# A change to a kernel

A Trainium2 kernel in Tile for eight cores. Each change is traced through the code before it is run; then its result is given, and at the end why.

## The inputs

From the reference program:

~~~python
D_MODEL = 1024
BATCH = 1
SEQ = 1024
DEPTH = 1
D_CONV = D_MODEL
CONV_WIDTH = 3
N_HEADS = 16
HEAD_DIM = 64
D_ATTN = N_HEADS * HEAD_DIM
ATTN_PATTERNS = ((128, 1), (512, 4), (2048, 16))
QB = 128
IN_COLS = 4 * D_CONV + 4 * D_ATTN + 2 * D_MODEL
EPS = 1e-6
kernel_name = "hybrid_gated_shortconv_dilated_alibi_attn"
_drawn_inputs = setup_float32
def setup_float32(seed: int = 0) -> dict:
    key = jax.random.key(0)
    ks = jax.random.split(key, 10)
    f32 = jnp.float32
    x = jax.random.normal(ks[0], (BATCH, SEQ, D_MODEL), f32)
    norm_g = 1.0 + 0.02 * jax.random.normal(ks[1], (DEPTH, D_MODEL), f32)
    w_in = jax.random.normal(ks[2], (DEPTH, D_MODEL, IN_COLS), f32) * D_MODEL ** -0.5
    b_merge = 0.01 * jax.random.normal(ks[3], (DEPTH, 2 * D_MODEL), f32)
    conv_w = jax.random.normal(ks[4], (DEPTH, CONV_WIDTH, D_CONV), f32) * CONV_WIDTH ** -0.5
    w_out_conv = jax.random.normal(ks[5], (DEPTH, D_CONV, D_MODEL), f32) * D_CONV ** -0.5
    w_out_attn = jax.random.normal(ks[6], (DEPTH, D_ATTN, D_MODEL), f32) * D_ATTN ** -0.5
    w_o = jax.random.normal(ks[7], (DEPTH, D_MODEL, D_MODEL), f32) * D_MODEL ** -0.5
    final_g = 1.0 + 0.02 * jax.random.normal(ks[8], (D_MODEL,), f32)
    return {"x": x, "norm_g": norm_g, "w_in": w_in, "b_merge": b_merge,
            "conv_w": conv_w, "w_out_conv": w_out_conv, "w_out_attn": w_out_attn,
            "w_o": w_o, "final_g": final_g}
def setup_float32(seed=0):
    import zlib
    import numpy as np
    out = dict(_drawn_inputs(seed))
    spreads = {}
    factors = {'norm_g': 3.994, 'b_merge': 29.547, 'final_g': 8.952}
    for name, (base, spread) in spreads.items():
        noise = np.random.default_rng([zlib.crc32(name.encode()), seed]).standard_normal(out[name].shape)
        drawn = base * np.exp(spread * noise) if base else spread * noise
        out[name] = __import__('jax').numpy.asarray(drawn.astype(out[name].dtype))
    for name, factor in factors.items():
        out[name] = (out[name] * factor).astype(out[name].dtype)
    return out
def setup_inputs():
    return {k: jnp.asarray(v).astype(jnp.bfloat16) for k, v in setup_float32(0).items()}
~~~

## The kernel

This version passes the check below. Lines that stand in the diff are not repeated here, as marked.

~~~python
import numpy as np
import concourse.bass as bass
from concourse import mybir
from concourse.libnrt import PhysicalAddress
from concourse.replica_groups import get_dma_mask_from_physical
AF = mybir.ActivationFunctionType
ALU = mybir.AluOpType
BF = mybir.dt.bfloat16
F32 = mybir.dt.float32
G8 = [list(range(8))]
EPS = 1e-6
NEG = -1.0e30
# ... lines 13 to 18 stand in the diff
    q = np.arange(128)[:, None]
    j = np.arange(1024)[None, :]
    delta = q + 896 - j
    c = np.zeros(delta.shape, np.int64)
    for window, d in ((128, 1), (512, 4), (2048, 16)):
        c += (delta >= 0) & (delta % d == 0) & (delta <= window)
    logc = np.where(c > 0, np.log(np.maximum(c, 1).astype(np.float64)), NEG).astype(np.float32)
    slopes = np.exp2(-8.0 * np.arange(1, 17) / 16).astype(np.float32)
    sl = np.zeros((128, 16), np.float32)
    sl[:, :] = -slopes[None, :]
    pair = (np.arange(128)[:, None] % 64 == np.arange(128)[None, :] % 64).astype(np.float32)
    return logc, sl, np.eye(128, dtype=np.float32), pair
def kernel(tc, ins, outs):
    nc = tc.nc
    logc_np, sl_np, eye_np, pair_np = _tables()
    logc_d = nc.inline_tensor(logc_np)
    sl_d = nc.inline_tensor(sl_np)
    eye_d = nc.inline_tensor(eye_np)
    pair_d = nc.inline_tensor(pair_np)
    x, w_in = ins["x"][0], ins["w_in"][0]
    out = outs[0][0]
    with (
        tc.sbuf_pool(name="const", bufs=1) as cp,
        tc.sbuf_pool(name="work", bufs=2) as wp,
        tc.psum_pool(name="pp", bufs=2) as pp,
        tc.psum_pool(name="ps", bufs=1) as ps,
    ):
        uh = [cp.tile([128, 8, b - a, 128], BF, name=f"uh{i}") for i, (a, b) in enumerate(PIECES)]
        rb = [cp.tile([128, 8, 64], BF, name=f"rb{i}") for i in range(2)]
        ra = [cp.tile([128, 8, 64], BF, name=f"ra{i}") for i in range(2)]
        rg = [cp.tile([128, 8, 2, 64], BF, name=f"rg{i}") for i in range(2)]
        oa = cp.tile([128, 8, 512], BF, name="oa")
        od = nc.dram_tensor("o_all", [512, 1024], BF)[:, :]
        xd = nc.dram_tensor("x_all", [1024, 1024], BF)[:, :]
        with tc.collective(
            replica_groups=G8,
            shared_outs=[t[:] for t in (*uh, *rb, *ra, *rg, oa)] + [xd, od],
            sems=18,
        ) as cc:
            with tc.manual_schedule():
                _body(tc, nc, cc, cp, wp, pp, ps, ins, x, w_in, out, eye_d, pair_d, sl_d, logc_d, uh, rb, ra, rg, oa, xd, od)
def _body(tc, nc, cc, cp, wp, pp, ps, ins, x, w_in, out, eye_d, pair_d, sl_d, logc_d, uh, rb, ra, rg, oa, xd, od):
    xo = cp.tile([128, 1024], BF, name="xo")
    nc.sync.dma_start(out=xo[:, 0:512], in_=x[:, 0:512])
    nc.scalar.dma_start(out=xo[:, 512:1024], in_=x[:, 512:1024])
    eye = cp.tile([128, 128], F32, name="eye")
    nc.scalar.dma_start(out=eye[:], in_=eye_d[:, :])
    mhalf = cp.tile([128, 1], F32, name="mhalf")
    nc.vector.memset(mhalf[:], -0.5)
    epst = cp.tile([128, 1], F32, name="epst")
    nc.vector.memset(epst[:], EPS)
    tiny = cp.tile([128, 1], F32, name="tiny")
    nc.scalar.activation(tiny[:], mhalf[:], AF.Sqrt, scale=-1.0)
    grow = cp.tile([8, 128], BF, name="grow")
    nc.scalar.dma_start(out=grow[:], in_=ins["norm_g"][0].rearrange("(k p) -> k p", k=8))
    warm = cp.tile([128, 512], BF, name="warm")
    nc.gpsimd.memset(warm[:], 0.0)
    pid = nc.sync.partition_id()
    wvz = cp.tile([128, 8, 256], BF, name="wvz")
    wst = {g: cp.tile([128, 8, 128], BF, name=f"w{g}")[:] for g in (0, 1, 2, 3, 4, 5, 8, 9)}
    wst[6] = wvz[:, :, 0:128]
    wst[7] = wvz[:, :, 128:256]
    def load_w(g):
        return nc.sync.dma_start(
            out=wst[g],
            in_=w_in[:, bass.ds(pid * 128 + g * 1024, 128)].rearrange("(k p) c -> p k c", p=128),
        )
    load_w(4)
    load_w(5)
    idn = cp.tile([128, 128], BF, name="idn")
    nc.vector.tensor_copy(idn[:], eye[:])
    xr = cp.tile([128, 1024], BF, name="xr")
    pair = cp.tile([128, 128], F32, name="pair")
    wps = pp.tile([128, 512], F32, name="mm")
    def warm_up(n):
        for _ in range(n):
            nc.tensor.matmul(wps[:], warm[:, 0:128], warm[:], start=True, stop=True)
    ss = cp.tile([128, 2], F32, name="ss")
    rs = cp.tile([128, 1], F32, name="rs")
    junk = wp.tile([128, 1024], BF, name="junk", tag="p0")
    warm_up(4)
    nc.scalar.activation(junk[:, 0:512], xo[:, 0:512], AF.Square, scale=1.0 / 32, accum_out=ss[:, 0:1])
    nc.vector.tensor_tensor_reduce(
        junk[:, 512:1024], xo[:, 512:1024], xo[:, 512:1024], 1.0 / 1024, 0.0, ALU.mult, ALU.add, ss[:, 1:2]
    )
    nc.vector.tensor_scalar(ss[:, 1:2], ss[:, 1:2], EPS, None, ALU.add)
    nc.scalar.activation(rs[:], ss[:, 0:1], AF.Sqrt, bias=ss[:, 1:2])
    nc.vector.reciprocal(rs[:], rs[:])
    gps = ps.tile([128, 8], BF, name="o")
    nc.tensor.transpose(gps[:], grow[:], idn[0:8, 0:8])
    gf = cp.tile([128, 8], F32, name="gf")
    nc.scalar.copy(gf[:], gps[:])
    warm_up(2)
    xs = cp.tile([128, 1024], BF, name="xs")
    tps, uss = [], []
    for j, (k0, k1) in enumerate(PIECES):
        cs = slice(k0 * 128, k1 * 128)
        nc.vector.tensor_scalar(xs[:, cs], xo[:, cs], rs[:], None, ALU.mult)
    for j, (k0, k1) in enumerate(PIECES):
        tp = ps.tile([128, k1 - k0, 128], BF, name=("pt", "s0", "s1", "o", "pt")[j])
        us = cp.tile([128, k1 - k0, 128], BF, name=f"us{j}")
        for k in range(k0, k1):
            nc.tensor.transpose(tp[:, k - k0, :], xs[:, k * 128 : (k + 1) * 128], idn[:])
        warm_up(1 if j < 4 else 3)
        for k in range(k0, k1):
            if j in (2, 4):
                nc.vector.tensor_scalar(us[:, k - k0, :], tp[:, k - k0, :], gf[:, k : k + 1], None, ALU.mult)
            else:
                nc.scalar.activation(us[:, k - k0, :], tp[:, k - k0, :], AF.Copy, scale=gf[:, k : k + 1])
        sem = cc.sems[j] if j < 4 else cc.sems[16]
        inc = cc.remote_dma_broadcast_einops(uh[j][:], us[:], remote_sem=sem, repeat="R p k s -> S p R k s")
        cc.wait_inc(sem, inc, acquire=[uh[j][:]])
        if j == 2:
            nc.gpsimd.memset(wvz[:, 0:1, 0:2], 0.0)
            load_w(6)
        if j == 4:
            nc.gpsimd.memset(wvz[:, 0:1, 128:130], 0.0)
            load_w(7)
    nsl = cp.tile([128, 2], F32, name="nsl")
    nc.sync.dma_start(out=nsl[:], in_=sl_d[:, bass.ds(pid * 2, 2)])
    logc = cp.tile([128, 1024], F32, name="logc")
    nc.sync.dma_start(out=logc[:], in_=logc_d[:, :])
    load_w(2)
    load_w(0)
    cw = cp.tile([128, 3], BF, name="cw")
    nc.sync.dma_start(out=cw[:], in_=ins["conv_w"][0].rearrange("t p -> p t"))
    load_w(3)
    load_w(1)
    bm = cp.tile([128, 2], BF, name="bm")
    for t in range(2):
        nc.sync.dma_start(
            out=bm[:, t : t + 1],
            in_=ins["b_merge"][0][bass.ds(pid * 128 + t * 1024, 128)].rearrange("(p o) -> p o", o=1),
        )
    load_w(8)
    load_w(9)
    wo = []
    for n in ("w_out_attn", "w_out_conv", "w_o"):
        t = cp.tile([128, 8, 1024], BF, name=n)
        nc.sync.dma_start(out=t[:], in_=ins[n][0].rearrange("(k p) e -> p k e", p=128))
        wo.append(t)
    woa, woc, wof = wo
    fg = cp.tile([128, 512], BF, name="fg", tag="g")
    for e in range(2):
        nc.sync.dma_start(
            out=fg[e * 64 : (e + 1) * 64, :],
            in_=ins["final_g"][e * 512 : (e + 1) * 512].unsqueeze(0).broadcast_to((64, 512)),
        )
    nc.sync.dma_start(out=pair[:], in_=pair_d[:, :])
    delta = wp.tile([128, 1024], F32, name="lg0")
    nc.gpsimd.iota(delta[:], [[-1, 1024]], base=896, channel_multiplier=1, allow_small_or_imprecise_dtypes=True)
# ... lines 170 to 175 stand in the diff
    pk = ps.tile([128, 1024], F32, name="s1")
    for k0, k1 in PIECES:
# ... lines 178 to 333 stand in the diff
            ogT[:, hf * 4 : hf * 4 + 4, :].rearrange("p a b -> p (a b)"),
            remote_sem=cc.sems[4 + hf],
# ... lines 336 to 475 stand in the diff
        return next(i for i, (r0, r1) in enumerate(GROUPS) if r0 <= r < r1)
    def chip_core(pa, rank):
        cores = (PhysicalAddress.from_phys(pa.phys - pa.phys % 8 + i, pa.node_id) for i in range(8))
        return next(c for c in cores if c.to_logical() % 8 == rank)
    def mask_of(src, dst):
        return 0xFFFF if src.phys == dst.phys else get_dma_mask_from_physical(src.phys, dst.phys)
    for arm in tc.SwitchCoreId([mybir.EngineType.Pool], n=128):
        me = arm.logical % 8
        dst = chip_core(arm.pa, 0)
        cc.remote_dma(
            land(me),
            yo1[:],
            remote_sem=cc.sems[11 + group_of(me)],
            pid=dst.pnc,
            routing_id=dst.rid,
            dma_engine_mask=mask_of(arm.pa, dst),
        )
        if me == 0:
            for i, (r0, r1) in enumerate(GROUPS):
                n = sum(mask_of(chip_core(arm.pa, r), dst).bit_count() for r in range(r0, r1))
                cc.wait_inc(cc.sems[11 + i], n, acquire=[od[r0 * 64 : r1 * 64, :]])
    with tc.If(pid == 0):
        for e in range(2):
            nc.sync.dma_start(
                out=out[0:512, e * 512 : (e + 1) * 512].rearrange("(r p) c -> p r c", p=64),
                in_=oa[e * 64 : (e + 1) * 64, :, :],
            )
        for r0, r1 in GROUPS:
            nc.sync.dma_start(out=out[512 + r0 * 64 : 512 + r1 * 64, :], in_=od[r0 * 64 : r1 * 64, :])
~~~

## The check

Each version is built for the chip and then run in the instruction-level simulator with its race detector on. The run must end, and the outputs must be finite and agree with the reference within bounds. A version can fail by a data race, a semaphore race, a deadlock, NaN or inf, wrong values, a read of memory that it has not written, or a refusal by the build. The simulator fills memory that was never written with NaN and refuses most reads of bytes that still belong to an earlier tile. Tile gives a tile its slot at its first write; tiles of one tag take their slots in the order in which the code first writes them, while other ready work may be reordered; a deadlock over slots is found when the kernel is built. The race detector takes semaphore waits and drains, with what follows from them, as order. Queue order serves between TensorE's matmuls and transposes, except in the row-tile case below; on another engine it does not order a compute instruction's write after an earlier compute instruction's read, whatever the distance. It also counts as data races, when nothing orders them, two engines on one PSUM bank and 32-partition quadrant, reads included; two matmuls from different row tiles of one tiling mode into one bank and quadrant; and two Pool instructions in which different Q7 cores both read or both write the same 16 partitions, the cores being counted from each operand's start partition. A wait on an engine's compute instruction covers its earlier compute instructions. Most reads of SBUF or PSUM bytes last written under another tensor's name are refused, padding included.

## Change 1, to the kernel above

~~~diff
--- before.py
+++ after.py
@@ -13,6 +13,59 @@
 GROUPS = ((0, 2), (2, 4), (4, 6), (6, 7), (7, 8))
 PIECES = ((0, 1), (1, 2), (2, 4), (4, 6), (6, 8))
 ALL = ("core_a", "core_b", "hbm")
+ORDER = (3, 2, 1, 0, 7, 6, 5, 4)
+ARRIVE = {6: 14.4, 7: 16.0, 2: 19.0, 0: 20.5, 3: 22.1, 1: 23.6, 8: 25.2, 9: 26.6}
+LAT = 0.13
+DBG = 0
+TWO = ("mm", "lg0", "lg1", "p0", "p1", "pts0", "pts1", "th3")
+class Op:
+    pass
+class Sched:
+    def __init__(self, slots):
+        self.ops, self.free = [], {r: [0.0] * n for r, n in slots.items()}
+    def op(self, eng, dur, fn, deps=(), at=0.0, prio=0.0, acq=(), rel=()):
+        o = Op()
+        o.eng, o.dur, o.fn, o.at, o.prio, o.acq, o.rel = eng, dur, fn, at, prio, acq, list(rel)
+        o.deps = [d for d in deps if d is not None]
+        o.n, o.end = len(self.ops), None
+        self.ops.append(o)
+        return o
+    def hold(self, slot, o):
+        self.free[slot].pop()
+        o.rel.append(slot)
+    def emit(self, clock):
+        todo = list(self.ops)
+        while todo:
+            best = None
+            for eng, now in clock.items():
+                ready = []
+                for o in todo:
+                    if o.eng != eng or any(d.end is None for d in o.deps) or any(not self.free[r] for r in o.acq):
+                        continue
+                    t = max([o.at] + [d.end + (LAT if d.eng != eng else 0.0) for d in o.deps])
+                    t = max([t] + [min(self.free[r]) + LAT for r in o.acq])
+                    ready.append((t, o))
+                if not ready:
+                    continue
+                first = min(t for t, _ in ready)
+                start = max(first, now if eng != "NET" else 0.0)
+                _, _, t, o = min((o.prio, o.n, t, o) for t, o in ready if t <= start + 1e-9)
+                start = max(t, start)
+                if best is None or (start, o.n) < best[:2]:
+                    best = (start, o.n, o)
+            start, _, o = best
+            for r in o.acq:
+                self.free[r].remove(min(self.free[r]))
+            o.end = start + o.dur
+            if o.eng != "NET":
+                clock[o.eng] = o.end
+            for r in o.rel:
+                self.free[r].append(o.end)
+            todo.remove(o)
+            if DBG: print("%8.3f %7.3f %s %s" % (start, o.dur, o.eng, o.prio))
+            if o.fn is not None:
+                o.fn()
+        return clock
 def input_shard_spec():
     return {"conv_w": (None, None, ALL), "x": (None, ALL, None)}
 def _tables():
@@ -170,6 +223,10 @@
     def ut(k, r0, r1):
         j = next(j for j, (a, b) in enumerate(PIECES) if a <= k < b)
         return uh[j][:, r0:r1, k - PIECES[j][0], :]
+    sc = Sched({t: 2 if t in TWO else 1 for t in ("s0", "s1", "pt", "o", *TWO)})
+    op = sc.op
+    def psum(tag, shape, dt=F32):
+        return (pp if tag == "mm" else ps).tile(shape, dt, name=tag)
     qT = cp.tile([128, 1024], BF, name="qT")
     kT = cp.tile([128, 1024], BF, name="kT")
     pq = ps.tile([128, 1024], F32, name="s0")
@@ -178,156 +235,282 @@
         for p, g in ((pq, 4), (pk, 5)):
             for hf in range(2):
                 for k in range(k0, k1):
-                    last_qk = nc.tensor.matmul(
+                    nc.tensor.matmul(
                         p[:, hf * 512 : (hf + 1) * 512],
                         wst[g][:, k, :],
                         ut(k, hf * 4, hf * 4 + 4),
                         start=k == 0,
                         stop=k == 7,
                     )
-    for hf in range(2):
+    def qk_evict(hf):
         hc = slice(hf * 512, (hf + 1) * 512)
-        nc.vector.tensor_copy(kT[:, hc], pk[:, hc])
-        nc.scalar.activation(qT[:, hc], pq[:, hc], AF.Copy, scale=0.125)
+        return (
+            op("DVE", 0.6, lambda: nc.vector.tensor_copy(kT[:, hc], pk[:, hc]), at=15.9),
+            op("ACT", 0.48, lambda: nc.scalar.activation(qT[:, hc], pq[:, hc], AF.Copy, scale=0.125), at=15.0),
+        )
+    ev0, ev1 = qk_evict(0), qk_evict(1)
+    sc.hold("s0", ev1[1])
+    sc.hold("s1", ev1[0])
     vb = cp.tile([128, 8, 128], BF, name="vb")
     sz = cp.tile([128, 8, 128], BF, name="sz")
-    def seq_unit(w, i0, evict):
+    expset = op("ACT", 1.3, None, deps=[ev0[1], ev1[1]])
+    def seq_unit(w, i0, at, prio):
         box = []
-        def half(j0):
-            if j0 == 0:
-                box.append(pp.tile([128, 4, 128], F32, name="mm"))
-            for j in range(j0, j0 + 2):
-                for k in range(8):
-                    nc.tensor.matmul(
-                        box[0][:, j, :],
-                        ut(k, i0 + j, i0 + j + 1).rearrange("p r s -> p (r s)"),
-                        w[:, k, :],
-                        start=k == 0,
-                        stop=k == 7,
-                    )
-            if j0 == 2:
-                evict(box[0], i0)
-        return [lambda: half(0), lambda: half(2)]
-    def v_evict(p, i0):
-        nc.vector.tensor_copy(vb[:, i0 : i0 + 4, :], p[:])
-    def za_evict(p, i0):
-        th = wp.tile([128, 4, 128], BF, name="th", tag="th3")
-        nc.scalar.activation(th[:], p[:], AF.Tanh, scale=0.5)
-        nc.vector.scalar_tensor_tensor(sz[:, i0 : i0 + 4, :], th[:], 1.0, p[:], ALU.add, ALU.mult)
-    def unit(g, hf, evict):
+        def part(j):
+            if j == 0:
+                box.append(psum("mm", [128, 4, 128]))
+            for k in range(8):
+                nc.tensor.matmul(
+                    box[0][:, j, :],
+                    ut(k, i0 + j, i0 + j + 1).rearrange("p r s -> p (r s)"),
+                    w[:, k, :],
+                    start=k == 0,
+                    stop=k == 7,
+                )
+        last = None
+        for j in range(4):
+            last = op("PE", 0.5, lambda j=j: part(j), deps=[last], at=at, prio=prio, acq=["mm"] if j == 0 else [])
+        return last, box
+    def unit(g, hf, prio):
         box = []
-        def half(k0):
+        def part(k0):
             if k0 == 0:
-                box.append(pp.tile([128, 512], F32, name="mm"))
-            for k in range(k0, k0 + 4):
+                box.append(psum("mm", [128, 512]))
+            for k in range(k0, k0 + 2):
                 nc.tensor.matmul(
                     box[0][:], wst[g][:, k, :], ut(k, hf * 4, hf * 4 + 4), start=k == 0, stop=k == 7
                 )
-            if k0 == 4:
-                evict(box[0])
-        return [lambda: half(0), lambda: half(4)]
+        last = None
+        for k0 in range(0, 8, 2):
+            last = op(
+                "PE", 0.5, lambda k0=k0: part(k0), deps=[last], at=ARRIVE[g], prio=prio, acq=["mm"] if k0 == 0 else []
+            )
+        return last, box
+    v_done = {}
+    sz_done = {}
+    def v_unit(i0):
+        pe, box = seq_unit(wst[6], i0, ARRIVE[6], 1)
+        v_done[i0] = op("DVE", 0.6, lambda: nc.vector.tensor_copy(vb[:, i0 : i0 + 4, :], box[0][:]), deps=[pe], rel=["mm"], prio=1)
+    def za_unit(i0, prio):
+        pe, box = seq_unit(wst[7], i0, ARRIVE[7], prio)
+        th = []
+        def tanh():
+            th.append(wp.tile([128, 4, 128], BF, name="th", tag="th3"))
+            nc.scalar.activation(th[0][:], box[0][:], AF.Tanh, scale=0.5)
+        t = op("ACT", 0.48, tanh, deps=[pe, expset], prio=prio, acq=["th3"])
+        sz_done[i0] = op(
+            "DVE",
+            0.6,
+            lambda: nc.vector.scalar_tensor_tensor(sz[:, i0 : i0 + 4, :], th[0][:], 1.0, box[0][:], ALU.add, ALU.mult),
+            deps=[t],
+            rel=["mm", "th3"],
+            prio=prio,
+        )
+    v_unit(0)
+    v_unit(4)
+    za_unit(0, 3)
+    za_unit(4, 30)
+    bias = [None, None]
+    def make_bias(h):
+        bias[h] = cp.tile([128, 1024], F32, name=f"bias{h}")
+        nc.vector.scalar_tensor_tensor(bias[h][:], delta[:], nsl[:, h : h + 1], logc[:], ALU.mult, ALU.add)
+    b_done = [op("DVE", 1.2, lambda h=h: make_bias(h), at=17.5, prio=2) for h in range(2)]
     u = cp.tile([128, 1026], BF, name="u")
     nc.gpsimd.memset(u[:, 0:2], 0.0)
     cwf = cp.tile([128, 3], F32, name="cwf")
+    cw_done = op("DVE", 0.07, lambda: nc.vector.tensor_copy(cwf[:], cw[:]), at=21.0, prio=29)
     bmh = cp.tile([128, 2], F32, name="bmh")
-    def conv_units(hf):
+    bm_done = op("DVE", 0.07, lambda: nc.vector.tensor_scalar(bmh[:], bm[:], 0.5, None, ALU.mult), at=25.0, prio=29)
+    recv = {}
+    u_done = []
+    def conv(hf, prio):
         b0 = hf * 512
-        box = {}
-        def e_cg(p):
-            box["cgs"] = wp.tile([128, 512], BF, name="cgs")
-            nc.scalar.copy(box["cgs"][:], p[:])
-        def e_xc(p):
-            nc.vector.tensor_tensor(u[:, 2 + b0 : 514 + b0], p[:], box["cgs"][:], ALU.mult)
-            box["cv"] = wp.tile([128, 512], F32, name="cv")
-            nc.gpsimd.tensor_scalar(box["cv"][:], u[:, b0 : b0 + 512], cwf[:, 0:1], None, ALU.mult)
-        def e_zc(p):
-            cv = box["cv"]
-            th2 = wp.tile([128, 512], F32, name="th2")
-            nc.scalar.activation(th2[:], p[:], AF.Tanh, scale=0.5)
-            for t in (1, 2):
-                nc.vector.scalar_tensor_tensor(
-                    cv[:], u[:, b0 + t : b0 + t + 512], cwf[:, t : t + 1], cv[:], ALU.mult, ALU.add
-                )
-            box["szc"] = wp.tile([128, 512], F32, name="szc")
-            nc.vector.scalar_tensor_tensor(box["szc"][:], th2[:], 1.0, p[:], ALU.add, ALU.mult)
-        def e_bg(p):
-            cv = box["cv"]
-            nc.vector.scalar_tensor_tensor(cv[:], box["szc"][:], 0.5, cv[:], ALU.mult, ALU.mult)
-            sa = cp.tile([128, 512], BF, name=f"sa{hf}")
-            nc.vector.tensor_tensor(sa[:], p[:], cv[:], ALU.mult)
+        cgs, cv, th2, szc = [], [], [], []
+        def e_cg():
+            cgs.append(wp.tile([128, 512], BF, name="cgs"))
+            nc.scalar.copy(cgs[0][:], bcg[0][:])
+        def e_xc():
+            nc.vector.tensor_tensor(u[:, 2 + b0 : 514 + b0], bxc[0][:], cgs[0][:], ALU.mult)
+        def tap0():
+            cv.append(wp.tile([128, 512], F32, name="cv"))
+            nc.gpsimd.tensor_scalar(cv[0][:], u[:, b0 : b0 + 512], cwf[:, 0:1], None, ALU.mult)
+        def tap(t):
+            nc.vector.scalar_tensor_tensor(
+                cv[0][:], u[:, b0 + t : b0 + t + 512], cwf[:, t : t + 1], cv[0][:], ALU.mult, ALU.add
+            )
+        def e_th():
+            th2.append(wp.tile([128, 512], F32, name="th2"))
+            nc.scalar.activation(th2[0][:], bzc[0][:], AF.Tanh, scale=0.5)
+        def e_zc():
+            szc.append(wp.tile([128, 512], F32, name="szc"))
+            nc.vector.scalar_tensor_tensor(szc[0][:], th2[0][:], 1.0, bzc[0][:], ALU.add, ALU.mult)
+        def e_cv():
+            nc.vector.scalar_tensor_tensor(cv[0][:], szc[0][:], 0.5, cv[0][:], ALU.mult, ALU.mult)
+        sa = cp.tile([128, 512], BF, name=f"sa{hf}")
+        def e_bg():
+            nc.vector.tensor_tensor(sa[:], bbg[0][:], cv[0][:], ALU.mult)
+        def send():
             inc = cc.remote_dma_broadcast_einops(
                 ra[hf][:], sa[:], remote_sem=cc.sems[6 + hf], rearrange="R p (S s) -> S p R s"
             )
             cc.wait_inc(cc.sems[6 + hf], inc, acquire=[ra[hf][:]])
-        return unit(2, hf, e_cg) + unit(0, hf, e_xc) + unit(3, hf, e_zc) + unit(1, hf, e_bg)
-    def gate_units(hf):
+        pcg, bcg = unit(2, hf, prio)
+        o1 = op("ACT", 0.48, e_cg, deps=[pcg, expset], rel=["mm"], prio=prio)
+        pxc, bxc = unit(0, hf, prio)
+        o2 = op("DVE", 0.6, e_xc, deps=[pxc, o1, *u_done], rel=["mm"], prio=prio)
+        u_done.append(o2)
+        o3 = op("POOL", 0.7, tap0, deps=[o2, cw_done], prio=prio)
+        o4 = op("DVE", 0.66, lambda: tap(1), deps=[o3], prio=prio + 1)
+        o5 = op("DVE", 0.66, lambda: tap(2), deps=[o4], prio=prio + 1)
+        pzc, bzc = unit(3, hf, prio)
+        o6 = op("ACT", 0.48, e_th, deps=[pzc, expset], prio=prio)
+        o7 = op("DVE", 0.6, e_zc, deps=[o6], rel=["mm"], prio=prio)
+        o8 = op("DVE", 0.6, e_cv, deps=[o7, o5], prio=prio)
+        pbg, bbg = unit(1, hf, prio)
+        o9 = op("DVE", 0.6, e_bg, deps=[pbg, o8], rel=["mm"], prio=prio)
+        o10 = op("POOL", 0.2, send, deps=[o9], prio=prio)
+        recv["a", hf] = op("NET", 3.0, None, deps=[o10])
+    tanhs = []
+    def gates(hf, prio):
         sg = cp.tile([128, 8, 2, 64], BF, name=f"sg{hf}")
-        def evict(t, p):
-            th3 = wp.tile([128, 512], BF, name="th3")
-            nc.scalar.activation(th3[:], p[:], AF.Tanh, bias=bmh[:, t : t + 1], scale=0.5)
-            nc.vector.tensor_scalar(
-                sg[:, :, t, :], th3[:].rearrange("p (a b) -> p a b", a=8), 0.5, 0.5, ALU.mult, ALU.add
-            )
-            if t == 0:
-                inc = cc.remote_dma_broadcast_einops(
-                    rg[hf][:].rearrange("p r t s -> p r (t s)"),
-                    sg[:].rearrange("p r t s -> p r (t s)"),
-                    remote_sem=cc.sems[8 + hf],
-                    rearrange="R p S s -> S p R s",
+        done = []
+        for t in (1, 0):
+            pe, box = unit(8 + t, hf, prio)
+            th3 = []
+            def tanh(t=t, th3=th3, box=box):
+                th3.append(wp.tile([128, 512], BF, name="th3"))
+                nc.scalar.activation(th3[0][:], box[0][:], AF.Tanh, bias=bmh[:, t : t + 1], scale=0.5)
+            def fin(t=t, th3=th3):
+                nc.vector.tensor_scalar(
+                    sg[:, :, t, :], th3[0][:].rearrange("p (a b) -> p a b", a=8), 0.5, 0.5, ALU.mult, ALU.add
                 )
-                cc.wait_inc(cc.sems[8 + hf], inc, acquire=[rg[hf][:]])
-        return unit(9, hf, lambda p: evict(1, p)) + unit(8, hf, lambda p: evict(0, p))
+            o1 = op("ACT", 0.48, tanh, deps=[pe, expset, bm_done], rel=["mm"], acq=["th3"], prio=prio)
+            tanhs.append(o1)
+            done.append(op("DVE", 0.3, fin, deps=[o1], rel=["th3"], prio=prio))
+        def send():
+            inc = cc.remote_dma_broadcast_einops(
+                rg[hf][:].rearrange("p r t s -> p r (t s)"),
+                sg[:].rearrange("p r t s -> p r (t s)"),
+                remote_sem=cc.sems[8 + hf],
+                rearrange="R p S s -> S p R s",
+            )
+            cc.wait_inc(cc.sems[8 + hf], inc, acquire=[rg[hf][:]])
+        recv["g", hf] = op("NET", 3.0, None, deps=[op("POOL", 0.2, send, deps=done, prio=prio)])
     ogT = cp.tile([128, 8, 128], BF, name="ogT")
-    st = {}
-    def qk(qb):
+    ogs = {0: [], 1: []}
+    def attend(qb, prio):
         n = (qb + 1) * 128
-        for c0 in range(0, n, 512):
-            for h in range(2):
-                hs = slice(h * 64, (h + 1) * 64)
-                if c0 == 0:
-                    st["s", h] = ps.tile([128, 1024], F32, name=f"s{h}")
-                c1 = min(c0 + 512, n)
-                nc.tensor.matmul(
-                    st["s", h][:, c0:c1], qT[hs, qb * 128 : n], kT[hs, c0:c1], start=True, stop=True
+        i0 = qb // 4 * 4
+        s, p, pts = [None, None], [None, None], [None, None]
+        st = {}
+        def qk():
+            for c0 in range(0, n, 512):
+                for h in range(2):
+                    hs = slice(h * 64, (h + 1) * 64)
+                    if c0 == 0:
+                        s[h] = psum(f"s{h}", [128, 1024])
+                    c1 = min(c0 + 512, n)
+                    nc.tensor.matmul(s[h][:, c0:c1], qT[hs, qb * 128 : n], kT[hs, c0:c1], start=True, stop=True)
+        def mx(h):
+            st["lg", h] = wp.tile([128, 1024], F32, name=f"lg{h}")
+            st["m", h] = cp.tile([128, 1], F32, name=f"m{h}_{qb}")
+            nc.vector.tensor_tensor_reduce(
+                st["lg", h][:, :n],
+                s[h][:, :n],
+                bias[h][:, 896 - qb * 128 : 1024],
+                -1.0,
+                3.0e38,
+                ALU.add,
+                ALU.min,
+                st["m", h][:],
+            )
+        def ex(h):
+            p[h] = wp.tile([128, 1024], BF, name=f"p{h}")
+            st["den", h] = cp.tile([128, 1], F32, name=f"den{h}_{qb}")
+            nc.scalar.activation(
+                p[h][:, :n], st["lg", h][:, :n], AF.Exp, bias=st["m", h][:], scale=-1.0, accum_out=st["den", h][:]
+            )
+        def rd(h):
+            st["rden", h] = cp.tile([128, 1], F32, name=f"rden{h}_{qb}")
+            nc.vector.reciprocal(st["rden", h][:], st["den", h][:])
+        def tr(h):
+            st["pt", h] = psum("pt", [128, 1024], BF)
+            for kb in range(qb + 1):
+                ks = slice(kb * 128, (kb + 1) * 128)
+                nc.tensor.transpose(st["pt", h][:, ks], p[h][:, ks], idn[:])
+        def cpy(h):
+            pts[h] = wp.tile([128, 1024], BF, name=f"pts{h}")
+            (nc.vector.tensor_copy, nc.scalar.copy)[h](pts[h][:, :n], st["pt", h][:, :n])
+        def pv(h):
+            if h == 0:
+                st["o"] = psum("o", [128, 128])
+            hs = slice(h * 64, (h + 1) * 64)
+            for kb in range(qb + 1):
+                ks = slice(kb * 128, (kb + 1) * 128)
+                nc.tensor.matmul(st["o"][:, hs], pts[h][:, ks], vb[:, kb, hs], start=kb == 0, stop=kb == qb)
+        def scale(h):
+            if h == 0:
+                st["og"] = cp.tile([128, 128], BF, name=f"og_{qb}")
+            hs = slice(h * 64, (h + 1) * 64)
+            nc.vector.scalar_tensor_tensor(
+                st["og"][:, hs], st["o"][:, hs], st["rden", h][:], sz[:, qb, hs], ALU.mult, ALU.mult
+            )
+        def out_t():
+            st["ot"] = psum("o", [128, 128], BF)
+            nc.tensor.transpose(st["ot"][:], st["og"][:], idn[:])
+        def out_c():
+            nc.scalar.activation(ogT[:, qb, :], st["ot"][:], AF.Copy, scale=0.5)
+        k = n / 1024
+        o_qk = op("PE", 0.1 + 0.5 * k, qk, deps=[*ev0, *ev1], prio=prio, acq=["s0", "s1"])
+        o_ex, o_rd, o_pv = [], [], []
+        o_mx = [
+            op("DVE", 0.07 + 1.07 * k, lambda h=h: mx(h), deps=[o_qk, b_done[h]], prio=prio, rel=[f"s{h}"], acq=[f"lg{h}"])
+            for h in range(2)
+        ]
+        o_cp = []
+        for h in range(2):
+            o_ex.append(op("ACT", 0.28 + 0.85 * k, lambda h=h: ex(h), deps=[o_mx[h], expset], prio=prio, acq=[f"p{h}"], rel=[f"lg{h}"]))
+            o_rd.append(op("DVE", 0.08, lambda h=h: rd(h), deps=[o_ex[h]], prio=prio))
+            o_tr = op("PE", 0.1 + 0.55 * k, lambda h=h: tr(h), deps=[o_ex[h]], prio=prio, acq=["pt"], rel=[f"p{h}"])
+            o_cp.append(
+                op(
+                    ("DVE", "ACT")[h],
+                    (0.07 + 0.53 * k, 0.06 + 0.85 * k)[h],
+                    lambda h=h: cpy(h),
+                    deps=[o_tr],
+                    prio=prio,
+                    rel=["pt"],
+                    acq=[f"pts{h}"],
                 )
-    def soft(qb, h):
-        n = (qb + 1) * 128
-        lg = wp.tile([128, 1024], F32, name=f"lg{h}")
-        m = wp.tile([128, 1], F32, name=f"m{h}")
-        nc.vector.tensor_tensor_reduce(
-            lg[:, :n], st["s", h][:, :n], bias[h][:, 896 - qb * 128 : 1024], -1.0, 3.0e38, ALU.add, ALU.min, m[:]
-        )
-        p = wp.tile([128, 1024], BF, name=f"p{h}")
-        den = wp.tile([128, 1], F32, name=f"den{h}")
-        nc.scalar.activation(p[:, :n], lg[:, :n], AF.Exp, bias=m[:], scale=-1.0, accum_out=den[:])
-        st["p", qb, h], st["den", qb, h] = p, den
-    def tr(qb, h):
-        n = (qb + 1) * 128
-        p = st["p", qb, h]
-        pt = ps.tile([128, 1024], BF, name="pt")
-        for kb in range(qb + 1):
-            ks = slice(kb * 128, (kb + 1) * 128)
-            nc.tensor.transpose(pt[:, ks], p[:, ks], idn[:])
-        pts = wp.tile([128, 1024], BF, name=f"pts{h}")
-        (nc.vector.tensor_copy, nc.scalar.copy)[h](pts[:, :n], pt[:, :n])
-        st["pts", h] = pts
-    def pv(qb, h):
-        if h == 0:
-            st["o"] = ps.tile([128, 128], F32, name="o")
-            st["og"] = wp.tile([128, 128], BF, name="og")
-        hs = slice(h * 64, (h + 1) * 64)
-        for kb in range(qb + 1):
-            ks = slice(kb * 128, (kb + 1) * 128)
-            nc.tensor.matmul(st["o"][:, hs], st["pts", h][:, ks], vb[:, kb, hs], start=kb == 0, stop=kb == qb)
-    def og_scale(qb, h):
-        hs = slice(h * 64, (h + 1) * 64)
-        rden = wp.tile([128, 1], F32, name=f"rden{h}")
-        nc.vector.reciprocal(rden[:], st["den", qb, h][:])
-        nc.vector.scalar_tensor_tensor(st["og"][:, hs], st["o"][:, hs], rden[:], sz[:, qb, hs], ALU.mult, ALU.mult)
-    def og_out(qb):
-        ot = ps.tile([128, 128], BF, name="o")
-        nc.tensor.transpose(ot[:], st["og"][:], idn[:])
-        nc.scalar.activation(ogT[:, qb, :], ot[:], AF.Copy, scale=0.5)
+            )
+        for h in range(2):
+            o_pv.append(
+                op(
+                    "PE",
+                    0.05 + 0.35 * k,
+                    lambda h=h: pv(h),
+                    deps=[o_cp[h], v_done[0], v_done[i0], *o_pv],
+                    prio=prio,
+                    acq=["o"] if h == 0 else [],
+                    rel=[f"pts{h}"],
+                )
+            )
+        o_sc = []
+        for h in range(2):
+            o_sc.append(
+                op(
+                    "DVE",
+                    0.2,
+                    lambda h=h: scale(h),
+                    deps=[o_rd[h], o_pv[1], sz_done[i0], *o_sc],
+                    prio=prio,
+                    rel=["o"] if h == 1 else [],
+                )
+            )
+        o_t = op("PE", 0.1, out_t, deps=o_sc, prio=prio - 0.5, acq=["o"])
+        ogs[qb // 4].append(op("ACT", 0.16, out_c, deps=[o_t], prio=prio - 0.5, rel=["o"]))
+    for i, qb in enumerate(ORDER):
+        attend(qb, 4 + i)
     def send_attn(hf):
         inc = cc.remote_dma_broadcast_einops(
             rb[hf][:],
@@ -336,140 +519,131 @@
             rearrange="R p (S s) -> S p R s",
         )
         cc.wait_inc(cc.sems[4 + hf], inc, acquire=[rb[hf][:]])
-    def tail_tile(shape, tag):
-        return pp.tile(shape, F32, name="mm") if tag is None else ps.tile(shape, F32, name=tag)
+    for hf in range(2):
+        o1 = op("POOL", 0.2, lambda hf=hf: send_attn(hf), deps=ogs[hf], prio=0)
+        recv["b", hf] = op("NET", 3.0, None, deps=[o1])
+        if hf == 0:
+            sent_a = o1
+    def send_x():
+        inc = cc.remote_dma_broadcast_einops(xd, xo[:], remote_sem=cc.sems[17], repeat="R p f -> S (R p) f")
+        cc.wait_inc(cc.sems[17], inc, acquire=[xd])
+        for h in range(2):
+            nc.sync.dma_start(out=xr[h * 64 : (h + 1) * 64, :], in_=xd[bass.ds(pid * 64 + h * 512, 64), :])
+    recv["x"] = op("NET", 9.0, None, deps=[op("POOL", 0.2, send_x, deps=[sent_a], prio=0, at=45.0)])
+    conv(0, 40)
+    gates(0, 45)
+    conv(1, 50)
+    gates(1, 55)
     mgs, gas = {}, {}
-    def y_units(hf, tags):
-        def piece(w, src, t, c, tag):
-            y = tail_tile([128, 4, 64], tag)
-            for m_ in range(c, c + 4):
+    def y_piece(hf, w, src, t, c, tag, deps, at, prio):
+        box = []
+        def part(m0):
+            if m0 == c:
+                box.append(psum(tag, [128, 4, 64]))
+            for m_ in range(m0, m0 + 2):
                 for k in range(8):
                     nc.tensor.matmul(
-                        y[:, m_ - c, :], w[:, k, m_ * 128 : (m_ + 1) * 128], src[:, k, :], start=k == 0, stop=k == 7
+                        box[0][:, m_ - c, :],
+                        w[:, k, m_ * 128 : (m_ + 1) * 128],
+                        src[:, k, :],
+                        start=k == 0,
+                        stop=k == 7,
                     )
+        def gate():
             g = cp.tile([128, 4, 64], F32, name=f"g{t}{c}")
-            nc.vector.tensor_tensor(g[:], y[:], rg[hf][:, c : c + 4, t, :], ALU.mult)
+            nc.vector.tensor_tensor(g[:], box[0][:], rg[hf][:, c : c + 4, t, :], ALU.mult)
             if t == 1:
-                gas[c] = g
+                gas[hf, c] = g
             else:
-                mgs[c] = cp.tile([128, 4, 64], BF, name=f"mg{c}")
-                nc.vector.tensor_tensor(mgs[c][:], gas[c][:], g[:], ALU.add)
-        return [
-            lambda: piece(woa, rb[hf], 1, 0, tags[0]),
-            lambda: piece(woa, rb[hf], 1, 4, tags[1]),
-            lambda: piece(woc, ra[hf], 0, 0, tags[2]),
-            lambda: piece(woc, ra[hf], 0, 4, tags[3]),
-        ]
-    def z_rows(hf, tz):
+                gas[hf, c, 0] = g
+        def merge():
+            mgs[hf, c] = cp.tile([128, 4, 64], BF, name=f"mg{c}")
+            nc.vector.tensor_tensor(mgs[hf, c][:], gas[hf, c][:], gas[hf, c, 0][:], ALU.add)
+        o1 = op("PE", 0.55, lambda: part(c), deps=deps, at=at, prio=prio, acq=[tag])
+        o2 = op("PE", 0.55, lambda: part(c + 2), deps=[o1], prio=prio)
+        o3 = op("DVE", 0.34, gate, deps=[o2, recv["g", hf]], prio=prio, rel=[tag])
+        return op("DVE", 0.34, merge, deps=[o3], prio=prio) if t == 0 else o3
+    def y_rows(hf, tags, prio, before):
+        a0 = y_piece(hf, woa, rb[hf], 1, 0, tags[0], [recv["b", hf], *before], 32.9, prio)
+        a1 = y_piece(hf, woa, rb[hf], 1, 4, tags[1], [recv["b", hf], a0], 32.9, prio)
+        c0 = y_piece(hf, woc, ra[hf], 0, 0, tags[2], [recv["a", hf], a0], 39.2, prio)
+        c1 = y_piece(hf, woc, ra[hf], 0, 4, tags[3], [recv["a", hf], a1], 39.2, prio)
+        return c0, c1
+    def z_rows(hf, tz, tp, mdone, prio):
         fs = cp.tile([128, 2], F32, name="fs")
         zg = cp.tile([128, 512], F32, name="zg")
-        pf = ps.tile([128, 1], F32, name="s0" if hf else "o")
+        sq, zs = [], []
         for c, (c0, c1) in enumerate(((0, 384), (384, 512))):
-            z = tail_tile([128, c1 - c0], tz[c])
-            for e in range(2):
-                nc.tensor.matmul(
-                    z[e * 64 : (e + 1) * 64, :],
-                    idn[:, hf * 64 : (hf + 1) * 64],
-                    xr[:, e * 512 + c0 : e * 512 + c1],
-                    start=True,
-                    stop=False,
-                )
-            for k in range(8):
-                for e in range(2):
-                    nc.tensor.matmul(
-                        z[e * 64 : (e + 1) * 64, :],
-                        mgs[k // 4 * 4][:, k % 4, :],
-                        wof[:, k, e * 512 + c0 : e * 512 + c1],
-                        start=False,
-                        stop=k == 7,
-                    )
-            junk2 = wp.tile([128, c1 - c0], BF, name="junk2", tag="th3")
-            nc.scalar.activation(junk2[:], z[:], AF.Square, scale=1.0 / 32, accum_out=fs[:, c : c + 1])
-            nc.vector.tensor_tensor(zg[:, c0:c1], z[:], fg[:, c0:c1], ALU.mult)
-            nc.tensor.matmul(pf[:], pair[:], fs[:, c : c + 1], start=c == 0, stop=c == 1)
+            box = []
+            def part(h, c=c, c0=c0, c1=c1, box=box):
+                if h == 0:
+                    box.append(psum(tz[c], [128, c1 - c0]))
+                    for e in range(2):
+                        nc.tensor.matmul(
+                            box[0][e * 64 : (e + 1) * 64, :],
+                            idn[:, hf * 64 : (hf + 1) * 64],
+                            xr[:, e * 512 + c0 : e * 512 + c1],
+                            start=True,
+                            stop=False,
+                        )
+                for k in range(h * 4, h * 4 + 4):
+                    for e in range(2):
+                        nc.tensor.matmul(
+                            box[0][e * 64 : (e + 1) * 64, :],
+                            mgs[hf, k // 4 * 4][:, k % 4, :],
+                            wof[:, k, e * 512 + c0 : e * 512 + c1],
+                            start=False,
+                            stop=k == 7,
+                        )
+            def square(c=c, c0=c0, c1=c1, box=box):
+                junk2 = wp.tile([128, c1 - c0], BF, name=f"junk2_{c}")
+                nc.scalar.activation(junk2[:], box[0][:], AF.Square, scale=1.0 / 32, accum_out=fs[:, c : c + 1])
+            def weigh(c=c, c0=c0, c1=c1, box=box):
+                nc.vector.tensor_tensor(zg[:, c0:c1], box[0][:], fg[:, c0:c1], ALU.mult)
+            d = 0.1 + (c1 - c0) / 384 * 0.9
+            o1 = op("PE", d, lambda f=part: f(0), deps=[mdone[0], recv["x"], *zs], at=45.5, prio=prio + c, acq=[tz[c]])
+            o2 = op("PE", d, lambda f=part: f(1), deps=[o1, mdone[1]], prio=prio + c)
+            zs = [o2]
+            sq.append(op("ACT", 0.2 + (c1 - c0) / 1000, square, deps=[o2], prio=prio))
+            zw = op("DVE", 0.1 + (c1 - c0) / 1000, weigh, deps=[o2, sq[-1]], prio=prio, rel=[tz[c]])
+        pf = []
+        def pairs():
+            pf.append(psum(tp, [128, 1]))
+            for c in range(2):
+                nc.tensor.matmul(pf[0][:], pair[:], fs[:, c : c + 1], start=c == 0, stop=c == 1)
         fr = cp.tile([128, 1], F32, name="fr")
-        if hf == 0:
-            fe = cp.tile([128, 1], F32, name="fe")
-            nc.vector.tensor_scalar(fe[:], pf[:], EPS, None, ALU.add)
-            nc.gpsimd.tensor_tensor(fr[:], fe[:], mhalf[:], ALU.pow)
-        else:
-            nc.scalar.activation(fr[:], pf[:], AF.Sqrt, bias=epst[:])
-            nc.vector.reciprocal(fr[:], fr[:])
         yo = cp.tile([128, 512], BF, name=f"yo{hf}")
-        nc.vector.tensor_scalar(yo[:, 0:320], zg[:, 0:320], fr[:], None, ALU.mult)
-        nc.scalar.activation(yo[:, 320:512], zg[:, 320:512], AF.Copy, scale=fr[:])
-        return yo
-    fills = []
-    def fill(n):
-        for _ in range(min(n, len(fills))):
-            fills.pop(0)()
-    def run(*us):
-        for f in us:
-            f()
-    v0 = seq_unit(wst[6], 0, v_evict)
-    v1 = seq_unit(wst[6], 4, v_evict)
-    za0 = seq_unit(wst[7], 0, za_evict)
-    za1 = seq_unit(wst[7], 4, za_evict)
-    run(*v0)
-    bias = []
-    def make_bias(h):
-        b = cp.tile([128, 1024], F32, name=f"bias{h}")
-        nc.vector.scalar_tensor_tensor(b[:], delta[:], nsl[:, h : h + 1], logc[:], ALU.mult, ALU.add)
-        bias.append(b)
-    run(*v1)
-    make_bias(0)
-    make_bias(1)
-    nc.vector.tensor_copy(cwf[:], cw[:])
-    order = [3, 2, 1, 0, 7, 6, 5, 4]
-    qk(order[0])
-    soft(order[0], 0)
-    soft(order[0], 1)
-    run(*za0)
-    fills += za1 + conv_units(0) + gate_units(0) + conv_units(1)
-    steps = {3: (1, 1, 1, 0), 2: (1, 1, 1, 0), 1: (1, 1, 0, 0), 0: (1, 1, 0, 0)}
-    for i, qb in enumerate(order):
-        nxt = order[i + 1] if i < 7 else None
-        n1, n2, n3, n4 = steps.get(qb, (1, 1, 1, 1))
-        if qb == 2:
-            nc.vector.tensor_scalar(bmh[:], bm[:], 0.5, None, ALU.mult)
-        fill(n1)
-        if nxt is not None:
-            qk(nxt)
-        tr(qb, 0)
-        if nxt is not None:
-            soft(nxt, 0)
-        fill(n2)
-        tr(qb, 1)
-        pv(qb, 0)
-        if nxt is not None:
-            soft(nxt, 1)
-        og_scale(qb, 0)
-        fill(n3)
-        pv(qb, 1)
-        og_scale(qb, 1)
-        fill(n4)
-        og_out(qb)
-        if qb == 0:
-            send_attn(0)
-            inc = cc.remote_dma_broadcast_einops(
-                xd, xo[:], remote_sem=cc.sems[17], repeat="R p f -> S (R p) f"
-            )
-            cc.wait_inc(cc.sems[17], inc, acquire=[xd])
-            for h in range(2):
-                nc.sync.dma_start(out=xr[h * 64 : (h + 1) * 64, :], in_=xd[bass.ds(pid * 64 + h * 512, 64), :])
-        if qb == 5:
-            fills += y_units(0, (None, None, None, None))
-    send_attn(1)
-    fill(len(fills))
-    gb = gate_units(1)
-    run(*gb[:2])
-    yo0 = z_rows(0, (None, None))
-    inc = cc.remote_dma_broadcast_einops(oa[:], yo0[:], remote_sem=cc.sems[10], repeat="R p f -> S p R f")
-    cc.wait_inc(cc.sems[10], inc, acquire=[oa[:]])
-    run(*gb[2:])
-    nc.scalar.activation(tiny[:], mhalf[:], AF.Sqrt, scale=-1.0)
-    run(*y_units(1, ("s0", "s1", "pt", "o")))
-    yo1 = z_rows(1, (None, None))
+        def root():
+            if hf == 0:
+                fe = cp.tile([128, 1], F32, name="fe")
+                nc.vector.tensor_scalar(fe[:], pf[0][:], EPS, None, ALU.add)
+                nc.gpsimd.tensor_tensor(fr[:], fe[:], mhalf[:], ALU.pow)
+            else:
+                nc.scalar.activation(fr[:], pf[0][:], AF.Sqrt, bias=epst[:])
+                nc.vector.reciprocal(fr[:], fr[:])
+        o_p = op("PE", 0.6, pairs, deps=sq, prio=prio, acq=[tp])
+        o_r = op("DVE", 0.1, root, deps=[o_p], prio=prio, rel=[tp])
+        o_n = op("NET", 0.8, None, deps=[o_r])
+        oy1 = op(
+            "DVE", 0.25, lambda: nc.vector.tensor_scalar(yo[:, 0:320], zg[:, 0:320], fr[:], None, ALU.mult), deps=[o_n, zw], prio=prio
+        )
+        oy2 = op(
+            "ACT", 0.25, lambda: nc.scalar.activation(yo[:, 320:512], zg[:, 320:512], AF.Copy, scale=fr[:]), deps=[o_n, zw], prio=prio
+        )
+        return yo, [oy1, oy2]
+    m0 = y_rows(0, ["mm"] * 4, 60, [])
+    yo0, y0_done = z_rows(0, ["mm"] * 2, "o", m0, 70)
+    def send_a():
+        inc = cc.remote_dma_broadcast_einops(oa[:], yo0[:], remote_sem=cc.sems[10], repeat="R p f -> S p R f")
+        cc.wait_inc(cc.sems[10], inc, acquire=[oa[:]])
+    a_sent = op("POOL", 0.2, send_a, deps=y0_done, prio=70)
+    sq_set = op(
+        "ACT", 1.3, lambda: nc.scalar.activation(tiny[:], mhalf[:], AF.Sqrt, scale=-1.0), deps=[*tanhs, *ogs[1]], prio=59
+    )
+    m1 = y_rows(1, ["s0", "s1", "pt", "o"], 65, [])
+    yo1, y1_done = z_rows(1, ["mm"] * 2, "s0", m1, 80)
+    op("POOL", 0.0, None, deps=[*y1_done, a_sent, sq_set])
+    sc.emit({"PE": 15.9, "DVE": 15.0, "ACT": 15.0, "POOL": 15.0, "NET": 0.0})
     def land(r):
         return od[r * 64 : r * 64 + 64, :].rearrange("p (e c) -> e p c", e=2)
     def group_of(r):
~~~

### Trace

**1. Hunks in order.**
- Header: `ORDER`, `ARRIVE`, `TWO` and a build-time list scheduler `Sched`, which picks the order in which lambdas emit instructions.
- `psum` helper: picks `pp` for "mm" and `ps` for s0, s1, pt, o.
- q/k eviction, v, za, bias, conv, gates and attention become ops. `m`, `den`, `rden`, `og` move from `wp` to per-qb `cp` names.
- Sends: the same sems 4 to 10 and 17, now Pool ops.
- Tail: `g{t}{c}`, `mg{c}`, `fs`, `zg`, `fr` keep one `cp` slot each for both halves. `junk2` leaves tag th3 for `junk2_0` and `junk2_1`. `yo0` and `yo1` go out as before.

**2. Is the scheduler sound for the tags it tracks?** An op is eligible only if `any(d.end is None ...)` is false and each `acq` tag has a free entry. A tag returns at `self.free[r].append(o.end)`, once its last reader is emitted. So for mm, s0, s1, pt, o, lg, p, pts and th3, a new tile's first write is emitted after the old tile's last read. Slot counts: mm 2 (`pp` bufs 2); s0, s1, pt, o 1 each (`ps` bufs 1); lg, p, pts, th3 2 (`wp` bufs 2). They agree. Banks: 2 + 2 + 2 + 1 + 1 = 8.

**3. Tiles alive before the emit.** `pq` and `pk` hold s0 and s1: `sc.hold("s0", ev1[1])` frees s0 at the second ACT copy to `qT`, and s1 goes at the second DVE copy to `kT`. The first-half copies precede these on the same engines. `delta` sits in tag lg0, unknown to `Sched`. The two `make_bias` ops have prio 2 at 17.5 and the first `mx` depends on `b_done[0]` with prio 4, so both biases go out before any `lg0`. Closed.

**4. Attention, first trip, qb=3.** n=512. `qk` writes s0 and s1 columns 0:512. `mx` reads them with bias 512:1024, then `ex`, `rd`, four transposes, copy. `pv` needs `v_done[0]` and covers kb 0..3; `scale` needs `sz_done[0]`. Middle trip qb=7: n=1024, i0=4, `pv` waits for `v_done[0]` and `v_done[4]`. Last trip qb=4: kb 0..4, the same pair. `scale(1)` depends on `o_rd[1]`, `o_pv[1]` and `o_sc[0]`, then releases "o"; `out_t` takes "o" afresh. Every read has an emitted writer.

**5. Can the greedy order lock on pt, pts and o?** `pv(0)` holds "o" until `scale(1)`, which needs `pv(1)`, hence pt. A later `tr(0)` holding pt must get a `pts0` slot. The older attend has the lower prio number, and its `tr(1)` needs only `o_ex[1]` and pt, so it is preferred at each choice. If nothing were eligible, `start, _, o = best` would raise, but no such state appears by hand. In the tail, `y_piece` a1 and c0 depend on a0's gate, so a waiting a0 holds just one mm slot and `gates(0)` keeps the other.

**6. Conv and gates.** `conv(1)` tap0 reads `u[:, 512:1024]`. Columns 512 and 513 come from half 0, and `*u_done` orders its `e_xc` first. `cw_done` precedes tap0; `bm_done` precedes the gate tanh. `cgs`, `cv`, `th2`, `szc` are made twice each in `wp` with two bufs. In `gates`, the default arguments `t=t, th3=th3, box=box` bind per iteration. The `bxc`, `bzc` and `bbg` lists exist before `emit` runs.

**7. Untracked slot `g1{c}`.** Could half 1's `gate` be emitted on DVE before half 0's `merge` reads the same slot? Same-queue inversion would be a true deadlock. Let T be the end of the last `gates(1)` matmul. Then `recv["g", 1]` is at T + 0.61 + 0.43 + 0.33 + 3.13, about T+4.5, and the half 1 gate is ready at T+4.63. Half 0 starting a0 at T, with no half 1 matmul in between: a0 gate ends 1.57, a1 runs 1.70–2.80, c0 2.80–3.90, gate 4.03–4.37, merge starts 4.37. On that clock the merge goes first by about 0.26. For c=4, merge starts near 5.47 and the half 1 gate near 7.2. Narrow, but build-time numbers are fixed constants. Not a failure.

**8. Untracked slot `mg0`.** Half 1 `merge` versus half 0 `z_rows` reads. On PE `y_rows(1)` has prio 65 and `z_rows(0)` prio 70 and 71. By the same clock, z0 chunk 0 part 0 runs about 5.0–6.0, y1 a1, c0, c1 about 6.0–9.3, and merge(1,0) is emitted near 8.7, while z0 chunk 1 `part(0)`, which reads `mgs[0, 0]`, follows near 10.3. So the new tile's write is emitted before the old tile's last reader. Is it a cycle? DVE waits there for PE. PE ahead of that read needs: y1 c1 (tag o free, a1's gate already earlier on DVE), z0 chunk 0 part 1 (merge(0,4), earlier on DVE), mm for chunk 1 (half 0 gates released, earlier on DVE), and `xr` through Pool and SP. None lies behind merge(1,0) in the DVE queue. With per-engine order it is a stall. It locks only if `manual_schedule` holds one global order across engines; the printed lines do not show that.

**9. `zg`, `fs`, `fr`.** With E the end of z0's last matmul, pairs read `fs` near E+0.6 and `yo0` scaling starts near E+2.4. z1's first square comes near E+2.7 and its `weigh` near E+3.4. Half 0 readers are emitted first.

**10. PSUM rules.** Each bank's groups stay sequential on PE: `part(j)` finishes column block j before j+1 starts, and `pv` finishes h=0 before h=1. The PSUM page of the Trainium skill says `first_mm` clears bits, not data, so finished blocks survive. The z groups for e=0 and e=1 lie on partitions 0–63 and 64–127, different quadrants. `weigh` is emitted after `square`, and Tile serializes two engines' accesses to one bank of a tile, so ACT and DVE do not share the bank at once. Heads of `qk` use different row tiles but different banks.

**11. Space, near the limit.** `cp`: shared 32768; through `pair` 27136; `xs`, `us`, `logc`, weights, `fg` 58368; through `bias` 26656; g, mg, zg, yo 9216; og 2048; small tiles at 32 B each 1984: 158176. `wp`: 16384 + 8192 + 8192 + 2048 + 2048 + 12288 + 2048 = 51200. The sum is 209376 against about 212,800 (the SBUF page gives about 208 KiB usable). It fits by about 3,400.

**12. Sends and semaphores.** Every core emits one identical order, so waits pair with the same sends. `send_x` issues the `xr` loads after `acquire=[xd]`, and z depends on `recv["x"]`. `root` emits the Pool `pow` before `send_a`. The `sq_set` reload follows all tanhs and exps, so nothing needs the old table again.

**13. Weighing.** No certain fault was found. The riskiest new access is merge(1,0) writing `mg0` ahead of half 0's last read; it is closed by `deps=[o1, mdone[1]]` and the mm releases lying earlier on DVE, provided order is per engine. The second is the margin on `g10`, 0.26 on step 7's clock. The forecast is a pass, with a slot deadlock as the main alternative.

Verdict before the run: it passes the check (chance of passing: 66 in 100).

### Result

The version passed the check.

## Why change 1 passed

A near version deadlocked:

~~~text
concourse.bass_interp.DeadlockException: Deadlock detected!
Tile rden0_604 (needed by I-605, InstReciprocal from kernel.py::432) is waiting for a slot of tag 'rden0' (without tag= or offset=, a tile's tag is its name) of pool 'work' (bufs=2); all of that tag's slots are held by rden0_529, rden0_564.
If the tiles on a line above must be live at the same time, raise bufs= for their tag or give some of them another tag.
Core 0, ins I-611, InstCustomDveAnt from kernel.py::414 deadlocked waiting for instruction I-605, InstReciprocal from kernel.py::432 to start in instruction I-611
[cut]
~~~

From that version to this one (the hunks that bear on the fault; 8 others are left out):

~~~diff
--- before.py
+++ after.py
@@ -17,4 +17,6 @@
 ARRIVE = {6: 14.4, 7: 16.0, 2: 19.0, 0: 20.5, 3: 22.1, 1: 23.6, 8: 25.2, 9: 26.6}
 LAT = 0.13
+DBG = 0
+TWO = ("mm", "lg0", "lg1", "p0", "p1", "pts0", "pts1", "th3")
 class Op:
     pass
@@ -221,5 +224,5 @@
         j = next(j for j, (a, b) in enumerate(PIECES) if a <= k < b)
         return uh[j][:, r0:r1, k - PIECES[j][0], :]
-    sc = Sched({"s0": 1, "s1": 1, "pt": 1, "o": 1, "mm": 2})
+    sc = Sched({t: 2 if t in TWO else 1 for t in ("s0", "s1", "pt", "o", *TWO)})
     op = sc.op
     def psum(tag, shape, dt=F32):
@@ -424,10 +427,10 @@
         def ex(h):
             p[h] = wp.tile([128, 1024], BF, name=f"p{h}")
-            st["den", h] = wp.tile([128, 1], F32, name=f"den{h}")
+            st["den", h] = cp.tile([128, 1], F32, name=f"den{h}_{qb}")
             nc.scalar.activation(
                 p[h][:, :n], st["lg", h][:, :n], AF.Exp, bias=st["m", h][:], scale=-1.0, accum_out=st["den", h][:]
             )
         def rd(h):
-            st["rden", h] = wp.tile([128, 1], F32, name=f"rden{h}")
+            st["rden", h] = cp.tile([128, 1], F32, name=f"rden{h}_{qb}")
             nc.vector.reciprocal(st["rden", h][:], st["den", h][:])
         def tr(h):
@@ -448,5 +451,5 @@
         def scale(h):
             if h == 0:
-                st["og"] = wp.tile([128, 128], BF, name="og")
+                st["og"] = cp.tile([128, 128], BF, name=f"og_{qb}")
             hs = slice(h * 64, (h + 1) * 64)
             nc.vector.scalar_tensor_tensor(
@@ -462,12 +465,12 @@
         o_ex, o_rd, o_pv = [], [], []
         o_mx = [
-            op("DVE", 0.07 + 1.07 * k, lambda h=h: mx(h), deps=[o_qk, b_done[h]], prio=prio, rel=[f"s{h}"])
+            op("DVE", 0.07 + 1.07 * k, lambda h=h: mx(h), deps=[o_qk, b_done[h]], prio=prio, rel=[f"s{h}"], acq=[f"lg{h}"])
             for h in range(2)
         ]
         o_cp = []
         for h in range(2):
-            o_ex.append(op("ACT", 0.28 + 0.85 * k, lambda h=h: ex(h), deps=[o_mx[h], expset], prio=prio))
+            o_ex.append(op("ACT", 0.28 + 0.85 * k, lambda h=h: ex(h), deps=[o_mx[h], expset], prio=prio, acq=[f"p{h}"], rel=[f"lg{h}"]))
             o_rd.append(op("DVE", 0.08, lambda h=h: rd(h), deps=[o_ex[h]], prio=prio))
-            o_tr = op("PE", 0.1 + 0.55 * k, lambda h=h: tr(h), deps=[o_ex[h]], prio=prio, acq=["pt"])
+            o_tr = op("PE", 0.1 + 0.55 * k, lambda h=h: tr(h), deps=[o_ex[h]], prio=prio, acq=["pt"], rel=[f"p{h}"])
             o_cp.append(
                 op(
~~~

The weak place is any tile whose slot `Sched` does not track. `rd` depends only on `deps=[o_ex[h]]`, while its reader `scale` waits for `o_rd[h]`, `o_pv[1]` and `sz_done[i0]`. The greedy order can therefore put reciprocals of later query blocks ahead of an earlier block's `scale` on DVE.

The near version shows this. There `rden0` came from `wp` with two slots, and no `acq` or `rel` named it. The message says `rden0_604`, needed by reciprocal I-605, waits while `rden0_529` and `rden0_564` hold both slots. I-611, the `tensor_tensor_reduce` in `mx`, waits behind I-605 on DVE. The only reader of `rden0` is `scale`, which also runs on DVE, so the `scale` that would free a slot sits behind I-605 in that queue; the message does not name it.

The passing version writes `st["rden", h] = cp.tile([128, 1], F32, name=f"rden{h}_{qb}")`. Eight blocks by two heads give sixteen names, so no reciprocal waits for a slot; `den` and `og` likewise. Reused work tags such as lg and p are now tracked: `acq=[f"lg{h}"]`, `acq=[f"p{h}"]`, counted two each through `TWO`.

The rule comes from the message and the stated Tile slot rule: where `manual_schedule` fixes each engine's order, a third tile of a two-slot tag needs an earlier tile whose last reader is not behind it in the queue.

On a chip. No chip run of this version is shown, and a pass in the simulator leaves that open.

The trace in hindsight. The forecast was right. Step 2 carried it, for tracked tags. `rden`, where the near version broke, was only listed in step 1; step 13 named `mg0` and `g10` instead.

Step 9 is false in its z1 times: "z1's first square comes near E+2.7 and its `weigh` near E+3.4". With z0's two chunks back to back, as on step 8's clock, the first mm slot returns near E+0.53, so z1 part 0 is ready near E+0.66, after pairs at E+0.59, which keep PE until E+1.19. z1's two parts then end near E+3.19, its square starts near E+3.32 and its `weigh` near E+4.03. Half 0's scaling, near E+2.48, still comes first.

Step 12's "follows all tanhs" is not closed: `deps=[*tanhs, *ogs[1]]` omits conv's `e_th` and the exps of blocks 0 to 3.

The pass shows that no slot cycle arose at `g10` or `mg0`. Whether the inversion in step 8 occurs stays unknown; that it would be harmless rested on a guess about per-engine order.

To carry over. When a build-time scheduler reorders emission, check every tile in a reused slot for an `acq`/`rel` pair or a name of its own, small per-row statistics included, because an untracked writer can get ahead of the reader that frees its slot on the same engine.
